# A change to a kernel

A Trainium2 kernel in raw Bass. Each change is traced through the code before it is run; then its result is given, and at the end why.

## The inputs

From the reference program:

~~~python
D_MODEL = 1024
BATCH = 1
SEQ = 256
DEPTH = 2
PLE_DIM = 256
N_NORMS = 6
EPS = 1e-6
D_RNN = 1024
N_RNN_BLOCKS = 16
RNN_BLOCK = D_RNN // N_RNN_BLOCKS
CONV_WIDTH = 4
LRU_C = 8.0
N_DIFF_HEADS = 8
DIFF_HEAD_DIM = 64
DIFF_V_DIM = 2 * DIFF_HEAD_DIM
D_QK = N_DIFF_HEADS * 2 * DIFF_HEAD_DIM
D_ATTN = N_DIFF_HEADS * DIFF_V_DIM
ROPE_THETA = 10000.0
Q_BLOCK = 128
D_FF = 3584
N_EXPERTS = 8
TOP_K = 2
N_DENSE_LAYERS = (DEPTH + 1) // 2
N_MOE_LAYERS = DEPTH // 2
D_IN = 2 * D_RNN + 2 * D_QK + D_ATTN + 2 * D_MODEL
SPLIT_POINTS = (D_RNN, 2 * D_RNN, 2 * D_RNN + D_QK, 2 * D_RNN + 2 * D_QK,
                2 * D_RNN + 2 * D_QK + D_ATTN, 2 * D_RNN + 2 * D_QK + D_ATTN + D_MODEL)
kernel_name = 'hybrid_rglru_diffattn_moe_block'
~~~

The reference program's inputs, by name, type and shape:

~~~text
x: float32 [1, 256, 1024]
p: float32 [2, 1, 256, 256]
positions: int32 [1, 256]
norm_g: float32 [2, 6, 1024]
w_in: float32 [2, 1024, 7168]
conv_w: float32 [2, 4, 1024]
conv_b: float32 [2, 1024]
lru_wa: float32 [2, 16, 64, 64]
lru_ba: float32 [2, 1024]
lru_wx: float32 [2, 16, 64, 64]
lru_bx: float32 [2, 1024]
lru_lam: float32 [2, 1024]
diff_lambda: float32 [2, 4, 64]
subln_g: float32 [2, 128]
w_proj_a: float32 [2, 1024, 1024]
w_proj_b: float32 [2, 1024, 1024]
w_out: float32 [2, 1024, 1024]
ffn_w_gate: float32 [1, 1024, 3584]
ffn_w_up: float32 [1, 1024, 3584]
ffn_w_down: float32 [1, 3584, 1024]
router_w: float32 [1, 1024, 8]
moe_w_gate: float32 [1, 8, 1024, 3584]
moe_w_up: float32 [1, 8, 1024, 3584]
moe_w_down: float32 [1, 8, 3584, 1024]
ple_w_proj: float32 [2, 256, 1024]
ple_w_gate: float32 [2, 1024, 1024]
~~~

## The kernel

This version passes the check below. Parts that the changes do not touch are left out, as marked.

~~~python
import math
from contextlib import ExitStack
import numpy as np
import concourse.bass as bass
from concourse import mybir
ALU = mybir.AluOpType
ACT = mybir.ActivationFunctionType
AX = mybir.AxisListType
F32 = mybir.dt.float32
F32R = mybir.dt.float32r
I32 = mybir.dt.int32
P = 128
D = 1024
SEQ = 256
DEPTH = 2
KT = D // P
# ... lines 17 to 20 left out
EPS = 1e-6
HEADS = 8
HD = 64
# ... lines 24 to 50 left out
def bass_hybrid_rglru_diffattn_moe(nc, x, p, positions, norm_g, w_in, conv_w, conv_b, lru_wa, lru_ba, lru_wx,
# ... lines 52 to 55 left out
    with ctx:
        base0 = 16512
        cursor = [base0]
        def at(name, off, shape, dt=F32):
            return nc.alloc_sbuf_tensor_at(name, shape, dt, offset=off)
        def keep(name, shape, dt=F32):
            off = cursor[0]
            size = 4 * int(np.prod(shape[1:]))
            cursor[0] = off + (size + 31) // 32 * 32
            return at(name, off, shape, dt)
        raw = [keep(f"raw{i}", [P, CH]) for i in range(RAW)]
        whi = [keep(f"whi{i}", [P, CH], F32R) for i in range(SPL)]
        wlo = [keep(f"wlo{i}", [P, CH], F32R) for i in range(SPL)]
        XF = keep("XF", [P, KT, SEQ])
        PF = keep("PF", [P, DEPTH, PKT, SEQ])
        IDENT = keep("IDENT", [P, P])
        SWAP = keep("SWAP", [P, P])
        ONES = keep("ONES", [P, P])
        BEFORE = keep("BEFORE", [P, P])
        IOTA = keep("IOTA", [P, P])
        MASK = keep("MASK", [P, SEQ])
        COS = keep("COS", [P, SEQ])
        SIN = keep("SIN", [P, SEQ])
        V1 = keep("V1", [P, 98])
        V2 = keep("V2", [P, P])
        SPLAM = keep("SPLAM", [P, DEPTH * KT])
        GSUB = keep("GSUB", [P, DEPTH])
        NLAM = keep("NLAM", [P, DEPTH])
        EPSC = keep("EPSC", [P, 1])
        RW = keep("RW", [P, KT, EXPERTS])
        STD = keep("STD", [P, SEQ])
        RINV = keep("RINV", [P, SEQ])
        RCOL = keep("RCOL", [P, BLK])
        JUNK = keep("JUNK", [P, 1])
        SM = keep("SM", [P, 160])
        RT = keep("RT", [P, 18, BLK, EXPERTS])
        AMX = keep("AMX", [P, 2, 4])
        ASUM = keep("ASUM", [P, 2, 4])
        AR = keep("AR", [P, 2, 4])
        JR = keep("JR", [P, BLK, MAX_JOBS + 1])
        JC = keep("JC", [P, BLK, MAX_JOBS + 1])
        JINFO = keep("JINFO", [P, 4], I32)
        arena = cursor[0]
        KB = 1024
        end = 229344
        a0 = arena
        HH = at("HH", a0, [P, KT, SEQ], F32R)
        HL = at("HL", a0 + 8 * KB, [P, KT, SEQ], F32R)
        o_rin = a0 + 16 * KB
        RIN = at("RIN", o_rin, [P, KT, SEQ + 3])
        o_bd = o_rin + 8 * KB + 128
        BD = at("BD", o_bd, [P, 2, KT, P])
        YAH = at("YAH", o_rin, [P, KT, SEQ], F32R)
        YAL = at("YAL", o_bd, [P, KT, SEQ], F32R)
        o_rt = o_bd + 8 * KB
        T2 = at("T2", o_rt, [P, KT, SEQ])
        IG = at("IG", o_rt + 8 * KB, [P, KT, SEQ])
        SC = at("SC", o_rt, [P, 2, 3 * SEQ])
        WT = at("WT", o_rt + 6 * KB, [P, 2, 3 * P])
        OSQ = at("OSQ", o_rt + 9 * KB, [P, 2, SEQ])
        o_gel = o_rt + 16 * KB
# ... lines 117 to 128 stand in the diff
        QS = at("QS", o_sga + 4 * KB, [P, 2, SEQ])
        COSR = at("COSR", o_sga + 6 * KB, [P, SEQ])
        SINR = at("SINR", o_sga + 7 * KB, [P, SEQ])
        top = o_sga + 8 * KB
        assert top <= end, (top, end)
        OALL, MSALL = Q, K
        YBH, YBL = HH, HL
        Z, ZSQ, HF = Q, K, at("HF", o_q + 16 * KB, [P, KT, SEQ])
        FH = at("FH", a0 + 16 * KB, [P, FT, SEQ], F32R)
        FL = at("FL", a0 + 44 * KB, [P, FT, SEQ], F32R)
        FS = at("FS", a0 + 72 * KB, [P, 2, 512])
        FA = at("FA", a0 + 76 * KB, [P, 2, 512])
        PP = (at("PP0", o_rt, [P, KT, SEQ]), at("PP1", o_q + 16 * KB, [P, KT, SEQ]))
        PG = at("PG", o_rt + 8 * KB, [P, 2, 512])
        PHI = at("PHI", o_rt + 12 * KB, [P, PKT, SEQ], F32R)
        PLO = at("PLO", o_rt + 14 * KB, [P, PKT, SEQ], F32R)
        HTH = at("HTH", a0, [P, BLK, D], F32R)
        HTL = at("HTL", a0 + 8 * KB, [P, BLK, D], F32R)
        XGH = at("XGH", a0 + 16 * KB, [P, KT, TOKENS], F32R)
        XGL = at("XGL", a0 + 20 * KB, [P, KT, TOKENS], F32R)
        ATH = at("ATH", a0 + 24 * KB, [P, FT, TOKENS], F32R)
        ATL = at("ATL", a0 + 38 * KB, [P, FT, TOKENS], F32R)
        o_m = a0 + 52 * KB
        FACC = at("FACC", o_q, [P, KT, SEQ])
        o_m = o_sga
        MS = at("MS", a0 + 52 * KB, [P, 2, 512])
        DSEL = at("DSEL", o_m, [P, BLK, TOKENS], F32R)
        DC = at("DC", o_m + 1 * KB, [P, BLK, TOKENS])
        S = at("S", o_m + 2 * KB, [P, SEQ])
        MA = at("MA", o_q + 8 * KB, [P, 2, 512])
        Y = at("Y", o_m + 4 * KB, [P, D])
        assert a0 + 56 * KB <= o_q
        XT = at("XT", o_q, [P, BLK, D])
        PT = at("PT", o_rt, [P, DEPTH * BLK, PLE])
        R1 = at("R1", o_rt + 4 * KB, [98, P])
        R2 = at("R2", o_rt + 5 * KB, [P, P])
        DL = at("DL", o_rt + 6 * KB, [P, DEPTH * 4, HD])
        POSI = at("POSI", o_gel, [P, SEQ], I32)
        POSF = at("POSF", o_gel + KB, [P, SEQ])
        TT = at("TT", o_gel + 2 * KB, [P, 4, SEQ])
        IFR = at("IFR", o_gel + 6 * KB, [P, 1])
        OT = at("OT", a0, [P, BLK, D])
        B = [ctx.enter_context(nc.psum_tensor(f"bank{i}", [P, 512], F32)) for i in range(8)]
        def sem(name):
            return ctx.enter_context(nc.semaphore(name))
        s_w = [sem(f"s_w{i}") for i in range(RAW)]
        s_hi = sem("s_hi")
        s_lo = sem("s_lo")
        s_pe = sem("s_pe")
        s_ld1 = sem("s_ld1")
        s_ld2 = sem("s_ld2")
        s_ldx = sem("s_ldx")
        s_bd = sem("s_bd")
        s_bdz = sem("s_bdz")
        s_pool = sem("s_pool")
        s_ac = sem("s_ac")
        s_dc = sem("s_dc")
        s_tp = sem("s_tp")
        s_tc = sem("s_tc")
        s_r0 = sem("s_r0")
        s_r1 = sem("s_r1")
        s_c0 = sem("s_c0")
        s_c1 = sem("s_c1")
        s_c2 = sem("s_c2")
        s_eva = sem("s_eva")
        s_evd = sem("s_evd")
        s_u = sem("s_u")
# ... lines 196 to 205 stand in the diff
        s_ge = sem("s_ge")
        s_tg = sem("s_tg")
        s_y = sem("s_y")
        s_yh = sem("s_yh")
        s_ya = sem("s_ya")
        s_qt = sem("s_qt")
        s_qs = sem("s_qs")
        s_qr = sem("s_qr")
        s_sc = sem("s_sc")
        s_mx = sem("s_mx")
        s_ex = sem("s_ex")
        s_df = sem("s_df")
        s_wt = sem("s_wt")
        s_wc = sem("s_wc")
# ... lines 220 to 225 stand in the diff
        s_ybh = sem("s_ybh")
        s_yb = sem("s_yb")
        s_m = sem("s_m")
        s_mh = sem("s_mh")
        s_ml = sem("s_ml")
        s_zq = sem("s_zq")
        s_zp = sem("s_zp")
        s_zm = sem("s_zm")
        s_zs = sem("s_zs")
        s_xn = sem("s_xn")
        s_xq = sem("s_xq")
        s_xm = sem("s_xm")
        s_xs = sem("s_xs")
        s_hf = sem("s_hf")
        s_hh = sem("s_hh")
        s_hl = sem("s_hl")
        f_g = sem("f_g")
        f_u = sem("f_u")
        f_s = sem("f_s")
        f_a = sem("f_a")
        f_h = sem("f_h")
        f_l = sem("f_l")
        s_ph = sem("s_ph")
        s_pl = sem("s_pl")
        s_pp = sem("s_pp")
        s_pr = sem("s_pr")
        s_pg = sem("s_pg")
        r_lg = sem("r_lg")
        r_d = sem("r_d")
        r_e = sem("r_e")
        r_sel = sem("r_sel")
        r_rk = sem("r_rk")
        r_j = sem("r_j")
        r_tp = sem("r_tp")
        r_th = sem("r_th")
        r_tl = sem("r_tl")
        m_z = sem("m_z")
        m_s = sem("m_s")
        m_a = sem("m_a")
        m_t = sem("m_t")
        m_th = sem("m_th")
        m_tl = sem("m_tl")
        m_d = sem("m_d")
        m_dc = sem("m_dc")
        m_p7 = sem("m_p7")
        m_b7 = sem("m_b7")
# ... lines 272 to 351 left out
        def _(pool):
# ... lines 353 to 357 left out
            pool.memset(EPSC[:, :], EPS).then_inc(s_pool, 1)
            pool.memset(RIN[:, :, 0:3], 0.0).then_inc(s_pool, 1)
# ... lines 360 to 385 left out
            pool.memset(RIN[:, :, 0:3], 0.0).then_inc(s_bdz, 1)
# ... lines 387 to 393 left out
        def _(act):
            chain = [0]
            def link(ins):
                chain[0] += 1
                ins.then_inc(s_ac, 1)
                act.wait_ge(s_ac, chain[0])
# ... lines 400 to 417 left out
            def hi(b, jobs=0):
                act.wait_ge(s_w[b % RAW], 16 * (b // RAW + 1) + 16 * (FFN // RAW) * jobs)
                for e in range(2):
# ... lines 421 to 423 left out
                    nc.scalar.activation(whi[b % SPL][:, r], raw[b % RAW][:, r], ACT.Copy).then_inc(s_hi, 1)
# ... lines 425 to 432 left out
            def gained(m):
                layer, n = m // 3, 2 * (m % 3)
                for i in range(4):
                    act.wait_ge(s_xn, 4 * m + i + 1)
                    for t in (2 * i, 2 * i + 1):
                        ins = nc.scalar.activation(HH[:, t, :], XF[:, t, :], ACT.Copy, scale=gcol(layer, n, t))
                    ins.then_inc(s_hh, 1)
            def root(m):
                act.wait_ge(s_xm, m + 1)
                nc.scalar.activation(STD[:, :], B[7][:, 0:SEQ], ACT.Sqrt, bias=EPSC[:, 0:1],
                                     scale=1.0 / D).then_inc(s_xs, 1)
            for n in range(4):
                act.wait_ge(s_tp, n + 1)
                nc.scalar.activation(XF[:, 2 * n:2 * n + 2, :], B[n][:, :].rearrange("p (t s) -> p t s", t=2),
                                     ACT.Copy).then_inc(s_xn, 1)
            act.wait_ge(s_tp, 5)
            nc.scalar.activation(V1[:, :], B[6][:, 0:98], ACT.Copy).then_inc(s_tc, 1)
            nc.scalar.activation(V2[:, :], B[6][:, 128:256], ACT.Copy).then_inc(s_tc, 1)
# ... lines 451 to 454 left out
            for b in range(1, SPL):
                hi(b)
            act.wait_ge(s_c0, 1)
            nc.scalar.activation(SM[:, 0:16], SM[:, 16:32], ACT.Exp).then_inc(s_c1, 1)
            nc.scalar.activation(SM[:, 64:68], SM[:, 68:72], ACT.Exp).then_inc(s_c1, 1)
            for n in range(2):
                act.wait_ge(s_tp, 6 + n)
                nc.scalar.activation(PF[:, n, :, :], B[4 + n][:, :].rearrange("p (t s) -> p t s", t=2),
                                     ACT.Copy).then_inc(s_tc, 1)
            act.wait_ge(s_r0, 1)
            nc.scalar.activation(SIN[:, :], TT[:, 0, :], ACT.Sin).then_inc(s_r1, 1)
            nc.scalar.activation(COS[:, :], TT[:, 1, :], ACT.Sin).then_inc(s_r1, 1)
            def sqrt_set():
                nc.scalar.activation(JUNK[:, :], EPSC[:, :], ACT.Sqrt)
            def postnorm(n):
                sqrt_set()
                act.wait_ge(s_zm, n + 1)
                nc.scalar.activation(STD[:, :], B[3][:, 0:SEQ], ACT.Sqrt, bias=EPSC[:, 0:1],
                                     scale=1.0 / D).then_inc(s_zs, 1)
            def pair(t, i):
                return t[:, 2 * i:2 * i + 2, :]
            def bank2(n):
                return B[n][:, :].rearrange("p (t s) -> p t s", t=2)
            def gate_functions(layer, j):
                for t in (2 * j, 2 * j + 1):
                    act.wait_ge(s_gt, KT * layer + t + 1)
                    bank = B[3 if t % 2 == 0 else 7]
                    col = layer * KT + t
                    link(nc.scalar.activation(T2[:, t, :], bank[:, 0:SEQ], ACT.Sigmoid, bias=V2[:, 80 + col:81 + col]))
                    nc.scalar.activation(IG[:, t, :], bank[:, SEQ:], ACT.Sigmoid, bias=V2[:, 96 + col:97 + col])
                    if layer == 0 and t == 0:
                        act.wait_ge(s_c2, 1)
                    ins = nc.scalar.activation(T2[:, t, :], T2[:, t, :], ACT.Tanh, scale=SPLAM[:, col:col + 1])
                    ins.then_inc(s_ga, 1)
            def mixer(layer):
                b = BASE[layer]
                for c in range(MIX):
                    hi(b + c + SPL)
                    if c == 0:
                        root(3 * layer)
                    if 4 <= c < 12:
                        i = c - 4
                        n = 8 * layer + i
                        if i >= 2:
                            act.wait_ge(s_qr, n - 1)
                        nc.scalar.activation(QT[:, i % 2, :, :], bank2(c % 3), ACT.Copy).then_inc(s_eva, 1)
# ... lines 501 to 507 stand in the diff
                                                       scale=RCOL[:, k:k + 1])
                        ins.then_inc(s_eva, 1)
                    elif c == 20:
                        act.wait_ge(s_evd, evd(layer, 19))
                        nc.scalar.activation(GEL[:, :, :], GEL[:, :, :], ACT.Gelu_apprx_tanh).then_inc(s_ge, 1)
                    elif c == 22:
                        act.wait_ge(s_y, layer + 1)
                        nc.scalar.activation(YAH[:, :, :], GEL[:, :, :], ACT.Copy).then_inc(s_yh, 1)
                    elif c >= 36:
                        i = c - 36
                        nc.scalar.activation(pair(Z, i), bank2(c % 3), ACT.Copy)
                        nc.scalar.activation(pair(ZSQ, i), bank2(c % 3), ACT.Square).then_inc(s_eva, 1)
                    if 2 <= c < 6:
# ... lines 521 to 532 stand in the diff
                        act.wait_ge(s_mx, n + 1)
                        sc, q = SC[:, h % 2, :], h % 2
                        for m in range(2):
                            nc.scalar.activation(sc[:, P * m:P * m + P], sc[:, P * m:P * m + P], ACT.Exp,
                                                 bias=AMX[:, q, m:m + 1], scale=HD ** -0.5,
                                                 accum_out=ASUM[:, q, m:m + 1])
                        for m in range(2):
                            r = sc[:, SEQ * (m + 1):SEQ * (m + 2)]
                            ins = nc.scalar.activation(r, r, ACT.Exp, bias=AMX[:, q, 2 + m:3 + m], scale=HD ** -0.5,
                                                       accum_out=ASUM[:, q, 2 + m:3 + m])
                        ins.then_inc(s_ex, 1)
                    if 21 <= c < 29:
                        i = c - 21
                        dst = pair(SGA, i) if i < 4 else pair(SGB, i - 4)
                        act.wait_ge(s_evd, evd(layer, c - 1))
                        nc.scalar.activation(dst, dst, ACT.Tanh, scale=0.5).then_inc(s_tg, 1)
                    h = c - 16
                    if 0 <= h < HEADS:
                        n = HEADS * layer + h
                        act.wait_ge(s_wt, n + 1)
                        if h >= 2:
                            act.wait_ge(s_o, n - 1)
                        nc.scalar.activation(WT[:, h % 2, :], B[6][:, 0:384], ACT.Copy).then_inc(s_wc, 1)
                    h = c - 17
                    if 0 <= h < HEADS:
                        n = HEADS * layer + h
                        act.wait_ge(s_o, n + 1)
                        if h >= 2:
                            act.wait_ge(s_om, n - 1)
                        nc.scalar.activation(OALL[:, h, :], B[7][:, 0:SEQ], ACT.Copy)
                        nc.scalar.activation(OSQ[:, h % 2, :], B[7][:, 0:SEQ], ACT.Square).then_inc(s_oc, 1)
                    h = c - 18
# ... lines 565 to 576 stand in the diff
                        nc.scalar.activation(YBH[:, 4 * g:4 * g + 4, :], OALL[:, 4 * g:4 * g + 4, :],
                                             ACT.Copy).then_inc(s_ybh, 1)
                    if 32 <= c < 36:
                        i = c - 32
                        act.wait_ge(s_m, 4 * layer + i + 1)
                        nc.scalar.activation(pair(YAH, i), pair(SGB, i), ACT.Copy, scale=0.5).then_inc(s_mh, 1)
            def split_p(layer):
                nc.scalar.activation(PHI[:, :, :], PF[:, layer, :, :], ACT.Copy).then_inc(s_ph, 1)
            def embed(b, layer, bank):
                hi(b + SPL)
                for n in range(4):
                    ins = nc.scalar.activation(pair(PP[layer], n), bank2(bank + n), ACT.Copy)
                ins.then_inc(s_pp, 1)
            def embed_gates(b, jobs, layer, z0):
                for i in range(4):
                    if i < 1 or not layer:
                        hi(b + i + SPL, jobs)
                    if i == 0:
                        root(3 * layer + 2)
                    act.wait_ge(s_pr, 4 * layer + i + 1)
                    nc.scalar.activation(PG[:, i % 2, :], PG[:, i % 2, :], ACT.Sigmoid).then_inc(s_pg, 1)
                    if i >= 1:
                        square_z(z0 + i, i - 1, Z)
                square_z(z0 + 4, 3, Z)
            def square_z(n, i, z):
                act.wait_ge(s_zp, n)
                nc.scalar.activation(pair(ZSQ, i), pair(z, i), ACT.Square).then_inc(s_zq, 1)
            mixer(0)
            postnorm(0)
            gained(1)
            squares(1)
            def dense(s, b, it):
                for n in range(2):
                    nb = b + n + SPL
                    act.wait_ge(s_w[nb % RAW], 16 * (nb // RAW + 1) + 32 * it)
                    for e in range(2):
                        act.wait_ge(s_pe, 2 * (b + n) + e + 1 + 24 * it)
                        r = slice(HC * e, HC * e + HC)
                        nc.scalar.activation(whi[nb % SPL][:, r], raw[nb % RAW][:, r], ACT.Copy).then_inc(s_hi, 1)
                    if n == 0 and isinstance(s, int) and s == 0:
                        root(1)
                q = (b - FFN0) // 2 % 2
                act.wait_ge(f_g, s + 3)
                nc.scalar.activation(FS[:, q, :], FS[:, q, :], ACT.Silu).then_inc(f_s, 1)
                act.wait_ge(f_a, s + 3)
                nc.scalar.activation(FH[:, bass.ds(2 * s, 2), :] if not isinstance(s, int) else pair(FH, s),
                                     FA[:, q, :].rearrange("p (t s) -> p t s", t=2), ACT.Copy).then_inc(f_h, 1)
            for s in range(2):
                dense(s, FFN0 + 2 * s, 0)
            with act.Fori(0, 2) as it:
                nc.scalar.activation(JUNK[:, :], EPSC[:, :], ACT.Silu)
# ... lines 628 to 647 left out
            for n in range(4):
                act.wait_ge(r_tp, n + 1)
                nc.scalar.activation(HTH[:, n // 2, 512 * (n % 2):512 * (n % 2) + 512], B[R_BANK[n]][:, :],
                                     ACT.Copy).then_inc(r_th, 1)
# ... lines 652 to 654 left out
            for u in range(2):
                act.wait_ge(m_p7, u + 1)
                nc.scalar.activation(XGH[:, 4 * u:4 * u + 4, :], B[7][:, :].rearrange("p (t s) -> p t s", t=4),
                                     ACT.Copy).then_inc(m_b7, 1)
            act.wait_ge(r_j, 1)
            jobs = act.value_load(JINFO[0:1, 0:1], min_val=EXPERTS, max_val=MAX_JOBS)
            with act.Fori(0, jobs) as j:
                nc.scalar.activation(JUNK[:, :], EPSC[:, :], ACT.Silu)
                for c in range(FFN):
# ... lines 664 to 668 left out
                    if c % 4 == 2 and 6 <= c <= 30:
                        f = (c - 6) // 4
                        act.wait_ge(m_t, 7 * j + f + 1)
                        nc.scalar.activation(ATH[:, 4 * f:4 * f + 4, :], B[6][:, :].rearrange("p (t s) -> p t s", t=4),
                                             ACT.Copy).then_inc(m_th, 1)
                    if c in GATHER[:2]:
                        u = GATHER.index(c)
                        act.wait_ge(m_p7, 4 + U7 * j + 5 + u + 1)
                        nc.scalar.activation(XGH[:, 4 * u:4 * u + 4, :],
                                             B[7][:, :].rearrange("p (t s) -> p t s", t=4), ACT.Copy).then_inc(m_b7, 1)
                nc.scalar.activation(Y[:, 0:512], B[4][:, :], ACT.Copy).then_inc(m_y0, 1)
# ... lines 680 to 686 left out
            for n in range(4):
                act.wait_ge(s_ot, n + 1)
                nc.scalar.activation(OT[:, n // 2, 512 * (n % 2):512 * (n % 2) + 512], B[n][:, :],
                                     ACT.Copy).then_inc(s_oo, 1)
        @block.vector
        def _(dve):
# ... lines 693 to 697 left out
            def link(ins):
                dve.wait_ge(s_dc, mark(ins))
# ... lines 700 to 718 left out
                    dve.wait_ge(s_tc, 2)
                for i in range(4):
                    dve.wait_ge(s_hh, 4 * (m if m < 4 else m - 1) + i + 1)
                    for t in (2 * i, 2 * i + 1):
                        ins = v.scalar_tensor_tensor(out=HL[:, t, :], in0=XF[:, t, :], scalar=gcol(layer, n, t),
                                                     in1=HH[:, t, :].bitcast(F32), op0=ALU.mult, op1=ALU.subtract)
                    ins.then_inc(s_hl, 1)
            def inverse(m):
                dve.wait_ge(s_xs, m + 1)
                link(v.reciprocal(RINV[:, :], STD[:, :]))
            def scaled(dst, src):
                return v.tensor_tensor(dst, src, RINV[:, :].unsqueeze(1).to_broadcast([P, 2, SEQ]), ALU.mult)
            def postnorm(n, z):
                layer, g = n // 3, 2 * (n % 3) + 1
                dve.wait_ge(s_zs, n + 1)
                link(v.reciprocal(RINV2[:, :], STD[:, :]))
                done = []
                def normal(i):
                    for t in (2 * i, 2 * i + 1):
                        ins = v.scalar_tensor_tensor(out=z[:, t, :], in0=z[:, t, :], scalar=gcol(layer, g, t),
                                                     in1=RINV2[:, :], op0=ALU.mult, op1=ALU.mult)
                    done.append(mark(ins))
                def add(i):
                    dve.wait_ge(s_dc, done[i])
                    v.tensor_tensor(pair(XF, i), pair(XF, i), pair(z, i), ALU.add).then_inc(s_xn, 1)
                normal(0)
                for i in range(1, 4):
                    normal(i)
                    add(i - 1)
                add(3)
            def convolve(layer, j):
                link(scaled(RIN[:, 2 * j:2 * j + 2, 3:], bank2(j % 3)))
                dve.sem_inc(s_evd, 1)
                if j == 0:
                    dve.wait_ge(s_bdz if layer else s_pool, 3 if layer else 15)
                for tap in range(4):
                    for t in (2 * j, 2 * j + 1):
                        w = V2[:, (layer * 4 + tap) * KT + t:(layer * 4 + tap) * KT + t + 1]
                        u = U[:, t, :]
                        r = RIN[:, t, tap:tap + SEQ]
                        if tap == 0:
                            col = 64 + layer * KT + t
                            ins = v.tensor_scalar(u, r, w, V2[:, col:col + 1], ALU.mult, ALU.add)
                        else:
                            ins = v.scalar_tensor_tensor(out=u, in0=r, scalar=w, in1=u, op0=ALU.mult, op1=ALU.add)
                    if tap < 3:
# ... lines 765 to 790 stand in the diff
                v.tensor_tensor(COSR[:, :], COS[:, :], RINV[:, :], ALU.mult)
                link(v.tensor_tensor(SINR[:, :], SIN[:, :], RINV[:, :], ALU.mult))
            def rotate(layer, i):
                n = 8 * layer + i
                dst = pair(Q, i) if i < 4 else pair(K, i - 4)
                cos, sin = (t[:, :].unsqueeze(1).to_broadcast([P, 2, SEQ]) for t in (COSR, SINR))
                dve.wait_ge(s_qs, n + 1)
                v.tensor_tensor(QS[:, :, :], bank2(6), sin, ALU.mult)
                link(v.tensor_tensor(dst, QT[:, i % 2, :, :], cos, ALU.mult))
                v.tensor_tensor(dst, dst, QS[:, :, :], ALU.add).then_inc(s_qr, 1)
            def mask_max(layer, h):
                n, q = HEADS * layer + h, h % 2
                dve.wait_ge(s_sc, n + 1)
                if h >= 2:
                    dve.wait_ge(s_wt, n - 1)
                for m in range(2):
                    v.tensor_tensor_reduce(SC[:, q, P * m:P * m + P], B[4 + m][:, 0:P], MASK[:, P:SEQ], 1.0,
                                           -3e38, ALU.add, ALU.max, AMX[:, q, m:m + 1])
                for m in range(2):
                    ins = v.tensor_tensor_reduce(SC[:, q, SEQ * (m + 1):SEQ * (m + 2)], B[4 + m][:, P:P + SEQ],
                                                 MASK[:, :], 1.0, -3e38, ALU.add, ALU.max, AMX[:, q, 2 + m:3 + m])
                link(ins)
                v.tensor_scalar(AMX[:, q, :], AMX[:, q, :], -HD ** -0.5, None, ALU.mult).then_inc(s_mx, 1)
            def difference(layer, h):
                n, q = HEADS * layer + h, h % 2
                dve.wait_ge(s_ex, n + 1)
                link(v.reciprocal(AR[:, q, :], ASUM[:, q, :]))
                odd = AR[:, q, :].rearrange("p (b m) -> p b m", m=2)[:, :, 1]
                v.tensor_scalar(odd, odd, NLAM[:, layer:layer + 1], None, ALU.mult)
                for b, r in ((0, SC[:, q, 0:P]), (1, SC[:, q, SEQ:2 * SEQ])):
                    ins = v.tensor_scalar(r, r, AR[:, q, 2 * b:2 * b + 1], None, ALU.mult)
                link(ins)
                v.scalar_tensor_tensor(out=SC[:, q, 0:P], in0=SC[:, q, P:2 * P], scalar=AR[:, q, 1:2],
                                       in1=SC[:, q, 0:P], op0=ALU.mult, op1=ALU.add)
                v.scalar_tensor_tensor(out=SC[:, q, SEQ:2 * SEQ], in0=SC[:, q, 2 * SEQ:3 * SEQ],
                                       scalar=AR[:, q, 3:4], in1=SC[:, q, SEQ:2 * SEQ], op0=ALU.mult,
                                       op1=ALU.add).then_inc(s_df, 1)
# ... lines 828 to 834 stand in the diff
                dve.wait_ge(s_ybh, 2 * layer + g + 1)
                r = lambda t: t[:, 4 * g:4 * g + 4, :]
                v.tensor_tensor(r(YBL), r(OALL), r(YBH).bitcast(F32), ALU.subtract).then_inc(s_yb, 1)
            def mixer(layer):
                b = BASE[layer]
                for c in range(MIX):
                    lo(b + c + SPL)
                    if c == 0:
                        inverse(3 * layer)
                        dve.sem_inc(s_ri, 1)
                    if c < 4:
                        convolve(layer, c)
                    if c == 4:
                        tables_scaled(layer)
                        dve.wait_ge(s_rt, layer + 1)
                        for k in range(BLK):
                            ins = v.tensor_copy(RCOL[:, k:k + 1], B[6][:, P * k:P * k + 1])
# ... lines 852 to 860 stand in the diff
                            dve.wait_ge(s_qr, 8 * layer + 8)
                        scaled(pair(SGA, c - 20), bank2(c % 3)).then_inc(s_evd, 1)
                    if 24 <= c < 28:
                        if c == 24:
                            dve.wait_ge(s_ya, layer + 1)
                        scaled(pair(SGB, c - 24), bank2(c % 3)).then_inc(s_evd, 1)
                    if c == 21:
                        dve.wait_ge(s_ge, layer + 1)
                        v.tensor_tensor(GEL[:, :, :], RIN[:, :, 3:], GEL[:, :, :], ALU.mult).then_inc(s_y, 1)
                    if c == 23:
                        dve.wait_ge(s_yh, layer + 1)
                        v.tensor_tensor(YAL[:, :, :], GEL[:, :, :], YAH[:, :, :].bitcast(F32),
                                        ALU.subtract).then_inc(s_ya, 1)
                    if 14 <= c < 22:
                        mask_max(layer, c - 14)
                    if 15 <= c < 23:
                        difference(layer, c - 15)
                    if 28 <= c < 32:
                        i = c - 28
                        if i == 0:
# ... lines 881 to 886 stand in the diff
                        split_heads(layer, c - 30)
                    if 32 <= c < 36:
                        i = c - 32
                        v.scalar_tensor_tensor(out=pair(SGB, i), in0=pair(SGB, i), scalar=1.0, in1=bank2(c % 3),
                                               op0=ALU.add, op1=ALU.mult).then_inc(s_evd, 1)
                        dve.wait_ge(s_evd, evd(layer, c))
                        v.tensor_tensor(pair(SGB, i), pair(SGB, i), pair(SGA, i), ALU.add).then_inc(s_m, 1)
                        dve.wait_ge(s_mh, 4 * layer + i + 1)
                        v.scalar_tensor_tensor(out=pair(YAL, i), in0=pair(SGB, i), scalar=0.5,
                                               in1=pair(YAH, i).bitcast(F32), op0=ALU.mult,
                                               op1=ALU.subtract).then_inc(s_ml, 1)
            def split_p(layer):
                dve.wait_ge(s_ph, layer + 1)
                v.tensor_tensor(PLO[:, :, :], PF[:, layer, :, :], PHI[:, :, :].bitcast(F32),
                                ALU.subtract).then_inc(s_pl, 1)
            def embed_gates(b, jobs, layer):
                for i in range(4):
                    if i < 1 or not layer:
                        lo(b + i + SPL, jobs)
                    else:
                        dve.wait_ge(s_pe, 2 * (b + i + 1) + 2 * FFN * jobs)
                    if i == 0:
                        inverse(3 * layer + 2)
                        dve.wait_ge(s_pp, layer + 1)
                    scaled(PG[:, i % 2, :].rearrange("p (t s) -> p t s", t=2), bank2(4 + i)).then_inc(s_pr, 1)
                    dve.wait_ge(s_pg, 4 * layer + i + 1)
                    v.tensor_tensor(pair(Z, i), PG[:, i % 2, :].rearrange("p (t s) -> p t s", t=2), pair(PP[layer], i),
                                    ALU.mult).then_inc(s_zp, 1)
            lo(0)
            gained(0)
            for b in range(1, SPL):
                lo(b)
            dve.wait_ge(s_ld2, 16 * N_LD2)
            link(v.tensor_copy(POSF[:, :], POSI[:, :]))
            link(v.tensor_scalar(TT[:, 0, :], POSF[:, :], IFR[:, 0:1], None, ALU.mult))
            magic = 1.5 * 2.0 ** 23
            link(v.tensor_scalar(TT[:, 1, :], TT[:, 0, :], 1.0 / (2 * math.pi), None, ALU.mult))
            link(v.tensor_scalar(TT[:, 1, :], TT[:, 1, :], magic, None, ALU.add))
            link(v.tensor_scalar(TT[:, 1, :], TT[:, 1, :], -magic, None, ALU.add))
            c1 = 6.28125
            c2 = math.floor((2 * math.pi - c1) * 2.0 ** 20) / 2.0 ** 20
            c3 = 2 * math.pi - c1 - c2
            for c in (c1, c2, c3):
                link(v.scalar_tensor_tensor(out=TT[:, 0, :], in0=TT[:, 1, :], scalar=-c, in1=TT[:, 0, :],
                                            op0=ALU.mult, op1=ALU.add))
            link(v.tensor_scalar(TT[:, 0, :], TT[:, 0, :], 3.1415925, -3.1415925, ALU.min, ALU.max))
            link(v.scalar_tensor_tensor(out=TT[:, 2, :], in0=TT[:, 0, :], scalar=-1.0, in1=TT[:, 0, :],
                                        op0=ALU.mult, op1=ALU.max))
            v.tensor_scalar(TT[:, 1, :], TT[:, 2, :], -1.0, math.pi / 2, ALU.mult, ALU.add).then_inc(s_r0, 1)
# ... lines 936 to 942 left out
            v.tensor_reduce(SM[:, 68:72], TT[:, 3, :].rearrange("p (a d) -> p a d", a=4), AX.X,
                            ALU.add).then_inc(s_c0, 1)
            dve.wait_ge(s_c1, 2)
            for layer in range(DEPTH):
# ... lines 947 to 949 left out
                v.tensor_scalar(NLAM[:, layer:layer + 1], NLAM[:, layer:layer + 1], -init, None, ALU.add)
                v.tensor_scalar(GSUB[:, layer:layer + 1], V1[:, 96 + layer:97 + layer], 1.0 - init, None, ALU.mult)
            y, s1, s2, poly = SM[:, 0:16], SM[:, 72:88], SM[:, 88:104], SM[:, 104:120]
            link(v.tensor_scalar(s1, y, 2.0, None, ALU.add))
            link(v.reciprocal(s1, s1))
# ... lines 955 to 957 left out
            for n in (15, 13, 11, 9, 7, 5, 3):
                link(v.scalar_tensor_tensor(out=poly, in0=poly, scalar=1.0 / n, in1=s2, op0=ALU.add, op1=ALU.mult))
            link(v.scalar_tensor_tensor(out=poly, in0=poly, scalar=1.0, in1=s1, op0=ALU.add, op1=ALU.mult))
            link(v.scalar_tensor_tensor(out=poly, in0=poly, scalar=2.0, in1=SM[:, 32:48], op0=ALU.mult, op1=ALU.add))
# ... lines 962 to 1009 left out
            link(v.reciprocal(RINV[:, :], STD[:, :]))
# ... lines 1011 to 1022 left out
            for b in range(BLK):
                v.tensor_scalar(desc[:, b, :], IOTA[:, 0:EXPERTS], -1.0, float(EXPERTS), ALU.mult, ALU.add)
# ... lines 1025 to 1027 left out
            for one, top in ((O1, M1), (O2, M2)):
# ... lines 1029 to 1033 left out
                link(v.scalar_tensor_tensor(out=rt(LG), in0=rt(one), scalar=-3e38, in1=rt(LG), op0=ALU.mult,
                                            op1=ALU.add))
            v.tensor_tensor(SM[:, 50:52].rearrange("p (b e) -> p b e", b=BLK), rt1(M2), rt1(M1),
                            ALU.subtract).then_inc(r_d, 1)
            v.tensor_tensor(rt(SEL), rt(O1), rt(O2), ALU.add).then_inc(r_sel, 1)
# ... lines 1039 to 1046 left out
            link(v.scalar_tensor_tensor(out=rt(RK), in0=B[0][:, 0:16].rearrange("p (b e) -> p b e", b=BLK),
                                        scalar=1.0, in1=rt(SEL), op0=ALU.add, op1=ALU.mult))
            link(v.tensor_scalar(JR[:, :, 0:EXPERTS], rt(RK), -1.0, None, ALU.add))
# ... lines 1050 to 1057 left out
            link(v.tensor_scalar(rt1(W1), ex, 1.0, None, ALU.add))
            link(v.reciprocal(rt1(W1), rt1(W1)))
# ... lines 1060 to 1062 left out
            link(v.tensor_tensor(rt(COMB), rt(COMB), rt(TMP), ALU.add))
# ... lines 1064 to 1067 left out
            link(v.tensor_tensor_scan(count, over, RT[:, TMP, 0, :], 0.0, ALU.add, ALU.add))
            link(v.tensor_scalar(SM[:, 140:141], count[:, EXPERTS - 1:EXPERTS], float(EXPERTS), None, ALU.add))
            for e in range(MAX_EXTRA):
# ... lines 1071 to 1073 left out
                link(v.tensor_tensor_reduce(junk, mt, IOTA[:, 0:EXPERTS], 1.0, 0.0, ALU.mult, ALU.add,
                                            SM[:, 141 + e:142 + e]))
                for b in range(BLK):
                    link(v.tensor_scalar(RT[:, W1, b, :], JR[:, b, 0:EXPERTS], -float(TOKENS), None, ALU.add))
                    link(v.tensor_tensor_reduce(junk, mt, RT[:, W1, b, :], 1.0, 0.0, ALU.mult, ALU.add,
                                                JR[:, b, EXPERTS + e:EXPERTS + e + 1]))
                    link(v.tensor_tensor_reduce(junk, mt, RT[:, COMB, b, :], 1.0, 0.0, ALU.mult, ALU.add,
# ... lines 1081 to 1089 left out
            with dve.Fori(0, jobs) as j:
                for c in range(FFN):
# ... lines 1092 to 1097 left out
                    if c in SCATTER:
# ... lines 1099 to 1102 left out
                        v.tensor_tensor(pair(FACC, i), pair(FACC, i), bank2(7), ALU.add).then_inc(m_b7, 1)
# ... lines 1104 to 1124 left out
            for i in range(4):
                dve.wait_ge(m_p7, 4 + U7 * jobs + i + 1)
                v.tensor_tensor(pair(FACC, i), pair(FACC, i), bank2(i), ALU.add).then_inc(s_zp, 1)
# ... lines 1128 to 1133 left out
        def _(pe):
# ... lines 1135 to 1203 left out
            def gate_products(layer, t):
# ... lines 1205 to 1209 left out
                if t >= 2:
                    pe.wait_ge(s_ga, n - 1)
                bank = B[3 if t % 2 == 0 else 7]
                for kind in range(2):
                    ins = mm(bank[:, SEQ * kind:SEQ * kind + SEQ], BD[:, kind, t, :], U[:, t, :],
# ... lines 1215 to 1224 left out
            def scores(layer, h):
                n = HEADS * layer + h
# ... lines 1227 to 1237 left out
            def turn(layer, h):
                n = HEADS * layer + h
# ... lines 1240 to 1242 left out
                sc = SC[:, h % 2, :]
                for i, c in enumerate((0, SEQ, SEQ + P)):
                    ins = nc.tensor.transpose(B[6][:, P * i:P * i + P], sc[:, c:c + P], IDENT[:, :])
                ins.then_inc(s_wt, 1)
            def values(layer, h):
                n = HEADS * layer + h
# ... lines 1249 to 1254 left out
                mm(B[7][:, 0:SEQ], V[:, 0, c], WT[:, h % 2, 0:SEQ], start=True, stop=False, skip_group_check=True)
                mm(B[7][:, P:SEQ], V[:, 1, c], WT[:, h % 2, SEQ:SEQ + P], start=False, stop=True,
                   skip_group_check=True).then_inc(s_o, 1)
            def head_square(layer, h):
                n = HEADS * layer + h
                pe.wait_ge(s_oc, n + 1)
                if h:
                    pe.wait_ge(s_oe, n)
                mm(B[3][:, 0:SEQ], ONES[:, :], OSQ[:, h % 2, :], start=True, stop=True).then_inc(s_om, 1)
            def mixer(layer):
                b = BASE[layer]
                for c in range(MIX):
# ... lines 1267 to 1274 left out
                    elif c < 28:
                        ready = lambda k: pe.wait_ge(s_hl, 12 * layer + k // 2 + 1) if k % 2 == 0 else None
                        chunk8(b + c, (HH, HL), bank, ready if c == 0 else None)
                    elif c < 32:
# ... lines 1279 to 1281 left out
                    elif c < 36:
# ... lines 1283 to 1491 left out
~~~

## The check

Each version is built for the chip and then run in the instruction-level simulator with its race detector on. The run must end, and the outputs must be finite and agree with the reference within bounds. A version can fail by a data race, a semaphore race, a deadlock, NaN or inf, wrong values, a read of memory that it has not written, or a refusal by the build. The simulator fills memory that was never written with NaN and refuses most reads of bytes that still belong to an earlier tile.

## Change 1, to the kernel above

~~~diff
--- before.py
+++ after.py
@@ -117,12 +117,12 @@
         GEL = at("GEL", o_gel, [P, KT, SEQ])
         SGB = at("SGB", o_gel, [P, KT, SEQ])
         U = at("U", o_gel, [P, KT, SEQ])
+        SQ = at("SQ", o_gel, [P, KT, SEQ])
         RINV2 = at("RINV2", o_gel, [P, SEQ])
         o_q = o_gel + 8 * KB
         Q = at("Q", o_q, [P, KT, SEQ])
         K = at("K", o_q + 8 * KB, [P, KT, SEQ])
         V = at("V", o_q + 16 * KB, [P, BLK, D])
-        SQ = at("SQ", o_q + 16 * KB, [P, KT, SEQ])
         o_sga = o_q + 24 * KB
         SGA = at("SGA", o_sga, [P, KT, SEQ])
         QT = at("QT", o_sga, [P, 2, 2, SEQ])
@@ -196,10 +196,10 @@
         s_gt = sem("s_gt")
         s_ga = sem("s_ga")
         s_sq = sem("s_sq")
+        s_iu = sem("s_iu")
         s_den = sem("s_den")
-        s_sc2 = sem("s_sc2")
+        s_bl = sem("s_bl")
         s_al = sem("s_al")
-        s_bl = sem("s_bl")
         s_ri = sem("s_ri")
         s_rt = sem("s_rt")
         s_rc = sem("s_rc")
@@ -220,6 +220,7 @@
         s_o = sem("s_o")
         s_oc = sem("s_oc")
         s_om = sem("s_om")
+        s_or = sem("s_or")
         s_oe = sem("s_oe")
         s_os = sem("s_os")
         s_yf = sem("s_yf")
@@ -501,7 +502,6 @@
                     elif 12 <= c < 16:
                         if c == 12:
                             act.wait_ge(s_rc, layer + 1)
-                            act.wait_ge(s_bl, layer + 1)
                         for k in range(BLK):
                             ins = nc.scalar.activation(V[:, k, 256 * (c - 12):256 * (c - 11)],
                                                        B[c % 3][:, 256 * k:256 * k + 256], ACT.Copy,
@@ -521,12 +521,15 @@
                         gate_functions(layer, c - 2)
                     if c == 6:
                         act.wait_ge(s_ga, KT * (layer + 1))
+                        act.wait_ge(s_iu, layer + 1)
                         nc.scalar.activation(SQ[:, :, :], T2[:, :, :], ACT.Sqrt).then_inc(s_sq, 1)
                     if c == 7:
                         nc.scalar.activation(T2[:, :, :], T2[:, :, :], ACT.Copy, bias=1.0).then_inc(s_den, 1)
-                    if c == 10:
-                        act.wait_ge(s_sc2, layer + 1)
-                        nc.scalar.activation(T2[:, :, :], T2[:, :, :], ACT.Copy, bias=-1.0, scale=2.0).then_inc(s_al, 1)
+                    if c in (12, 16):
+                        g = (c - 12) // 4
+                        act.wait_ge(s_bl, KT * layer + 4 * g + 4)
+                        r = T2[:, 4 * g:4 * g + 4, :]
+                        nc.scalar.activation(r, r, ACT.Copy, bias=-1.0, scale=2.0).then_inc(s_al, 1)
                     h = c - 14
                     if 0 <= h < HEADS:
                         n = HEADS * layer + h
@@ -565,12 +568,13 @@
                     if 0 <= h < HEADS:
                         n = HEADS * layer + h
                         act.wait_ge(s_om, n + 1)
-                        nc.scalar.activation(MSALL[:, h, :], B[3][:, 0:SEQ], ACT.Copy).then_inc(s_oe, 1)
+                        nc.scalar.activation(MSALL[:, h, :], B[3][:, 0:SEQ], ACT.Copy, bias=EPS,
+                                             scale=1.0 / P).then_inc(s_oe, 1)
                     if c == 28:
-                        act.wait_ge(s_oe, HEADS * (layer + 1))
+                        act.wait_ge(s_or, HEADS * (layer + 1))
                         for g in range(2):
                             r = MSALL[:, 4 * g:4 * g + 4, :]
-                            nc.scalar.activation(r, r, ACT.Sqrt, bias=EPSC[:, 0:1], scale=1.0 / P).then_inc(s_os, 1)
+                            nc.scalar.activation(r, r, ACT.Sqrt).then_inc(s_os, 1)
                     if c in (29, 30):
                         g = c - 29
                         act.wait_ge(s_yf, 2 * layer + g + 1)
@@ -765,26 +769,24 @@
                         link(ins)
                     else:
                         ins.then_inc(s_u, 1)
-            def recurrence(layer, step):
-                if step == 0:
-                    dve.wait_ge(s_ga, KT * (layer + 1))
-                    v.tensor_tensor(IG[:, :, :], IG[:, :, :], U[:, :, :], ALU.mult)
-                elif step == 1:
+            def input_gates(layer):
+                dve.wait_ge(s_ga, KT * (layer + 1))
+                v.tensor_tensor(IG[:, :, :], IG[:, :, :], U[:, :, :], ALU.mult).then_inc(s_iu, 1)
+            def recurrence_input(layer, i):
+                if i == 0:
                     dve.wait_ge(s_den, layer + 1)
-                    link(v.reciprocal(T2[:, :, :], T2[:, :, :]))
-                elif step == 2:
                     dve.wait_ge(s_sq, layer + 1)
-                    v.scalar_tensor_tensor(out=SQ[:, :, :], in0=SQ[:, :, :], scalar=2.0, in1=T2[:, :, :],
-                                           op0=ALU.mult, op1=ALU.mult).then_inc(s_sc2, 1)
-                elif step == 3:
-                    dve.wait_ge(s_sc2, layer + 1)
-                    v.tensor_tensor(IG[:, :, :], IG[:, :, :], SQ[:, :, :], ALU.mult).then_inc(s_bl, 1)
-                else:
-                    dve.wait_ge(s_bl, layer + 1)
-                    dve.wait_ge(s_al, layer + 1)
-                    for t in range(4 * (step - 4), 4 * (step - 3)):
-                        ins = v.tensor_tensor_scan(RIN[:, t, 3:], T2[:, t, :], IG[:, t, :], 0.0, ALU.mult, ALU.add)
-                    link(ins)
+                    dve.wait_ge(s_iu, layer + 1)
+                link(v.reciprocal(T2[:, i, :], T2[:, i, :]))
+                link(v.scalar_tensor_tensor(out=SQ[:, i, :], in0=SQ[:, i, :], scalar=2.0, in1=T2[:, i, :],
+                                            op0=ALU.mult, op1=ALU.mult))
+                v.tensor_tensor(IG[:, i, :], IG[:, i, :], SQ[:, i, :], ALU.mult).then_inc(s_bl, 1)
+            def scan(layer, g):
+                dve.wait_ge(s_bl, KT * layer + 4 * g + 4)
+                dve.wait_ge(s_al, 2 * layer + g + 1)
+                for i in range(4 * g, 4 * g + 4):
+                    ins = v.tensor_tensor_scan(RIN[:, i, 3:], T2[:, i, :], IG[:, i, :], 0.0, ALU.mult, ALU.add)
+                link(ins)
             def tables_scaled(layer):
                 if layer == 0:
                     dve.wait_ge(s_r1, 2)
@@ -828,7 +830,6 @@
             def normalise_heads(layer, g):
                 ms, o = (t[:, 4 * g:4 * g + 4, :] for t in (MSALL, OALL))
                 dve.wait_ge(s_os, 2 * layer + g + 1)
-                link(v.reciprocal(ms, ms))
                 v.scalar_tensor_tensor(out=o, in0=o, scalar=GSUB[:, layer:layer + 1], in1=ms, op0=ALU.mult,
                                        op1=ALU.mult).then_inc(s_yf, 1)
             def split_heads(layer, g):
@@ -852,9 +853,15 @@
                         ins.then_inc(s_rc, 1)
                     if 5 <= c < 13:
                         rotate(layer, c - 5)
-                    if 7 <= c < 13:
-                        recurrence(layer, c - 7)
+                    if c == 6:
+                        input_gates(layer)
+                    if 8 <= c < 16:
+                        recurrence_input(layer, c - 8)
+                    if c in (13, 17):
+                        scan(layer, (c - 13) // 4)
                     if 16 <= c < 20:
+                        if c == 16:
+                            dve.wait_ge(s_bl, KT * (layer + 1))
                         scaled(pair(GEL, c - 16), bank2(c % 3)).then_inc(s_evd, 1)
                     if 20 <= c < 24:
                         if c == 20:
@@ -881,6 +888,10 @@
                             dve.wait_ge(s_tg, 8 * layer + 8)
                         v.scalar_tensor_tensor(out=pair(SGA, i), in0=pair(SGA, i), scalar=1.0, in1=bank2(c % 3),
                                                op0=ALU.add, op1=ALU.mult).then_inc(s_evd, 1)
+                    if 19 <= c < 27:
+                        h = c - 19
+                        dve.wait_ge(s_oe, HEADS * layer + h + 1)
+                        v.reciprocal(MSALL[:, h, :], MSALL[:, h, :]).then_inc(s_or, 1)
                     if c in (28, 29):
                         normalise_heads(layer, c - 28)
                     if c in (30, 31):
~~~

### Trace

1. The diff, hunk by hunk.
- SQ moves from `o_q + 16 * KB` (V's bytes) to `o_gel` (the bytes of GEL, SGB, U, RINV2).
- Semaphores: `s_sc2` goes; `s_iu` and `s_or` come; `s_bl` is kept, on another line.
- ACT c=12: the wait on `s_bl` before the V evacuation goes.
- ACT c=6 gains a wait on `s_iu`. The single T2 affine at c=10 becomes two halves, at c=12 and c=16.
- ACT MSALL: scale and EPS move into the copy out of B[3]; the Sqrt at c=28 waits on `s_or`.
- DVE: `recurrence` splits into `input_gates` (c=6), `recurrence_input` (c=8..15, one i each) and `scan` (c=13, 17).
- DVE: the reciprocal of MSALL becomes one per head, at c=19..26. GEL at c=16 waits on `s_bl`.

2. Does SQ at its new place overwrite live U? ACT c=6 waits `s_ga` at KT*(layer+1) and `s_iu` at layer+1. `s_iu` is raised by `v.tensor_tensor(IG[:, :, :], IG[:, :, :], U[:, :, :], ALU.mult)`, the last DVE read of U. PE's reads of U end before `s_gt`, on which ACT waits for each t. GEL is written at c=16 behind `dve.wait_ge(s_bl, KT * (layer + 1))`, after the last SQ read, i=7 at c=15. The move is ordered.

3. Can the new wait at ACT c=6 hang? DVE at c=6 runs rotate(1) first, which needs `s_qs` at 8*layer+2 and therefore QT[1], evacuated by ACT at c=5. `input_gates` needs the gates that ACT finished at c=5. The PE lines for the swap are left out; nothing printed needs ACT past c=6 here. No cycle shows.

4. V without its `s_bl` wait: SQ no longer shares V's 8 KB at `o_q + 16 * KB`, so that wait has nothing left to protect.

5. The counts of `s_bl` and `s_al`. Layer 0: c=8 gives `s_bl` 1, c=11 gives 4, c=15 gives 8. ACT c=12 waits 4, c=16 waits 8. `s_al` is 1 after c=12 and 2 after c=16; scan(0) at c=13 waits 1, scan(1) at c=17 waits 2. For layer 1 the waits are 12 and 16, then 3 and 4. At DVE c=15 `recurrence_input(7)` stands ahead of mask_max(1) and difference(0), and at ACT c=16 the affine stands ahead of the exponential of head 2. No cycle.

6. Arithmetic of one trip. With t the tanh: SQ = sqrt(t), T2 = 1/(1+t), SQ becomes 2·SQ·T2, IG is multiplied by it, and T2 becomes 2·T2 − 1. The reciprocal and the SQ product are linked, so the next reader sees finished data; the Trainium skill's Vector engine page warns that DRAIN alone does not make such a read safe. The formula matches the old one.

7. T2 and IG now live until c=17 instead of c=12. Does anything else use those bytes by then? `T2 = at("T2", o_rt, [P, KT, SEQ])` puts T2[t] at o_rt + t KB. `SC = at("SC", o_rt, [P, 2, 3 * SEQ])` gives each half 3·256·4 = 3 KB: SC[0] covers T2[0..2], SC[1] covers T2[3..5]. WT starts at o_rt + 6 KB, 1.5 KB per half: WT[0] covers T2[6] and half of T2[7], WT[1] the rest of T2[7] and IG[0]. OSQ at o_rt + 9 KB covers IG[1] and IG[2].

8. First half: scan(0) at c=13 reads T2[0..3] and IG[0..3] and is linked. mask_max(0) at c=14 then writes SC[0], that is T2[0..2]. This is safe.

9. Second half: mask_max(1) runs at DVE c=15, with q=1. It writes SC[:, 1, 0:256] (T2[3], finished), SC[:, 1, 256:512] (T2[4]) and SC[:, 1, 512:768] (T2[5]). T2[4] and T2[5] at that point hold 1/(1+t) from c=12 and c=13; their affine is at ACT c=16 and their scan at DVE c=17. So masked scores replace the decay factors of tiles 4 and 5. In the old code all scans ended at c=12, before the first mask_max at c=14.

10. Is the conflict also unordered between engines? ACT c=15 takes the exponentials of head 1 in SC[1] and raises `s_ex` to 2. At c=16 ACT waits only `act.wait_ge(s_bl, KT * layer + 4 * g + 4)`, that is 8, met by DVE at c=15, besides the wait in hi(). It then rewrites T2[4..7] in place with `nc.scalar.activation(r, r, ACT.Copy, bias=-1.0, scale=2.0)`. DVE c=16 runs difference(1), which waits `dve.wait_ge(s_ex, n + 1)` with value 2, already raised at ACT c=15, and reads SC[1] from 256 on, the same T2[4] and T2[5], and writes T2[4] of them. Neither waits for the other: the affine's `s_al` is awaited only at DVE c=17, and `s_df` 2 is not awaited by ACT before the affine. hi() waits on raw loads and, in lines left out, presumably slot reuse; no printed line orders it after difference(1). The architecture page states that engines run independently unless a semaphore joins them, so these writes race.

11. A second pair: ACT c=16 copies B[6] into WT[:, 0, :] after `s_wt` 1, over T2[6] and part of T2[7]. scan(1) on DVE at c=17 reads T2[6] and T2[7] after `s_al` 2, which ACT raises before the WT copy. DVE c=17 runs lo(20) ahead of the scan, and lo(20) waits for hi(20) at ACT c=17, which stands after that copy; so the copy always comes before the scan, which then reads T2[6] and T2[7] overwritten: for these two instructions, not a race.

12. The remaining places. Per-head reciprocal: DVE c=19+h waits `s_oe` h+1, raised by ACT at c=18+h. ACT c=28 waits `s_or` 8, complete at DVE c=26. The result sqrt(1/(ms/128 + EPS)) is multiplied in directly, so removing the old reciprocal is right. The Copy bias is an immediate, as 1.0 is elsewhere. These close.

13. Weighing. The new semaphores and the SQ move hold. The delayed second half of the recurrence collides with SC and WT. Tiles 4 and 5 would be wrong on every schedule; the unordered accesses of steps 10 and 11 arise inside layer 0's mixer, and the race detector meets them first. The forecast is a data race, with wrong values as the next candidate.

Verdict before the run: it fails with a data race (chance of passing: 3 in 100).

### Result

The version failed with a data race.

~~~text
RaceCondition: Single-core race (core 0)
READ(T2_96) without proper synchronization with prior op WRITE(SC_98) which is Activation instruction #125, but this READ is only synchronized with Activation instructions through #120.
Prior Instruction I-1625 : ACT Activation out=[dt.float32@SC_98_set+1024:[[1536, 128], [1, 256]], dt.float32@ASUM_85_set+6:[[8, 128], [1, 1]]] in=[dt.float32@SC_98_set+1024:[[1536, 128], [1, 256]], dt.float32@AMX_84_set+6:[[8, 128], [1, 1]], 0.125, 0] func=ActivationFunctionType.Exp 
Current Instruction I-1633 : ACT Activation wait:S[s_bl]>=8 out=[dt.float32@T2_96_set+1024:[[2048, 128], [1, 1024]]] in=[dt.float32@T2_96_set+1024:[[2048, 128], [1, 1024]], -1, 2, 0] func=ActivationFunctionType.Copy  update:S[s_al]++1
~~~

## Trying a fix

Steps 9 and 10 found it: `T2_96_set+1024` (T2[4..7], I-1633) meets `SC_98_set+1024` (I-1625, head 1's exponential). The message pairs the affine with ACT #125, not `difference`. Repair: finish both scans before `mask_max(0)` at c=14; this also clears step 11's WT overlap.

~~~diff
--- before.py
+++ after.py
@@ -526,6 +526,6 @@
                     if c == 7:
                         nc.scalar.activation(T2[:, :, :], T2[:, :, :], ACT.Copy, bias=1.0).then_inc(s_den, 1)
-                    if c in (12, 16):
-                        g = (c - 12) // 4
+                    if c in (10, 12):
+                        g = (c - 10) // 2
                         act.wait_ge(s_bl, KT * layer + 4 * g + 4)
                         r = T2[:, 4 * g:4 * g + 4, :]
@@ -856,8 +856,9 @@
                     if c == 6:
                         input_gates(layer)
-                    if 8 <= c < 16:
-                        recurrence_input(layer, c - 8)
-                    if c in (13, 17):
-                        scan(layer, (c - 13) // 4)
+                    if c in (11, 13):
+                        scan(layer, (c - 11) // 2)
+                    if 8 <= c < 12:
+                        for i in (2 * (c - 8), 2 * (c - 8) + 1):
+                            recurrence_input(layer, i)
                     if 16 <= c < 20:
                         if c == 16:
~~~

Two tiles per trip bring `s_bl` to 4 at DVE c=9 and 8 at c=11. The affines follow at ACT c=10 and c=12, the scans at DVE c=11 and c=13, so T2 and IG are dead before SC, WT or OSQ. The waits point to earlier trips, so no cycle shows. The per-head reciprocals from c=19 on have not yet run; they and the left-out PE lines are the remaining risk, which looks small. Chance of passing: 88 in 100.

The patched version passed the check.

The pass confirms that nothing the simulator's race detector reports remains, and that the outputs agree; the patched version was not run on a chip. The patch cures the overlap by ending the recurrence before the score buffer is written. It gives up one tile per trip: c=8..11 take two each. The `s_bl` wait before GEL at c=16 now repeats the one in scan(1). Neither hunk was tested alone.

## Why change 1 failed

The rule is the message's: a read needs synchronization with the prior write, on one engine too. Before the change, order kept SC off T2's bytes: the affine ran at ACT c=10 and the linked scans ended at DVE c=12, ahead of mask_max(0) at c=14. The change put the second affine at ACT c=16, behind head 1's exponential on the same bytes, and its wait on `s_bl` does not cover that exponential's completion. A chip is harmed too: mask_max(1) overwrites T2[4] and T2[5] before the affine, by the code's own order, so the scan gets values made from the scores as decay factors (not run on a chip).

The trace in hindsight. Step 9 decided it. Step 10 set the affine against DVE's difference(1); the reported pair, with both instructions on ACT, it mentions without testing.

False is step 13: "the unordered accesses of steps 10 and 11 arise inside layer 0's mixer, and the race detector meets them first". The detector first met the ACT pair, which neither step names as a race.

Steps 2, 3 and 10 leaned on left-out lines, step 10 with "presumably slot reuse". Step 11's second pair was not reported; in the patched version scan(1) stands at DVE c=13, linked ahead of mask_max(0), whose `s_mx` ACT awaits at c=14, before the WT copy at c=16. The pass supports, in the simulator, the SQ move, the per-head reciprocals and the semaphore counts as patched.

To carry over. When a change makes the last use of a buffer later, list every buffer that overlaps it in bytes and check that the next write to those bytes through each of them, on every engine, is ordered after that new last use. Test a read after a write on one engine for a completion wait, as well as pairs across engines.
